# A change to a kernel

A Trainium2 kernel in Tile for eight cores. Each change is traced through the code before it is run; then its result is given, and at the end why.

## The inputs

From the reference program:

~~~python
D_MODEL = 1024
BATCH = 1
SEQ = 512
DEPTH = 1
SSD_EXPAND = 2
SSD_D_INNER = SSD_EXPAND * D_MODEL
SSD_HEAD_DIM = 64
SSD_HEADS = SSD_D_INNER // SSD_HEAD_DIM
SSD_GROUPS = 4
SSD_HEADS_PER_GROUP = SSD_HEADS // SSD_GROUPS
SSD_STATE = 128
SSD_CONV = 4
SSD_CHUNK = 128
SSD_BC = SSD_GROUPS * SSD_STATE
SSD_XBC = SSD_D_INNER + 2 * SSD_BC
SSD_IN = SSD_D_INNER + SSD_XBC + SSD_HEADS
SGU_WIDTH = D_MODEL
SGU_GROUPS = 8
SGU_GROUP_DIM = SGU_WIDTH // SGU_GROUPS
SGU_CHUNK = 128
SGU_IN = 2 * SGU_WIDTH
N_BRANCH = 2
GATE_IN = N_BRANCH * D_MODEL
IN_COLS = SSD_IN + SGU_IN + GATE_IN
MIX_WIDTH = SSD_D_INNER + SGU_WIDTH
D_FF = 2816
FFN_CONV = 3
NORM_EPS = 1e-6
LN_EPS = 1e-5
kernel_name = "hybrid_ssd_sgu_convffn_block"
~~~

The reference program's inputs, by name, type and shape, before any split over the cores:

~~~text
x: bfloat16 [1, 512, 1024]
norm1_w: bfloat16 [1, 1024]
w_in: bfloat16 [1, 1024, 9248]
b_gate: bfloat16 [1, 2048]
conv_a_w: bfloat16 [1, 4, 3072]
conv_a_b: bfloat16 [1, 3072]
dt_bias: bfloat16 [1, 32]
a_log: bfloat16 [1, 32]
d_skip: bfloat16 [1, 32]
ssd_norm_w: bfloat16 [1, 2048]
uv_b: bfloat16 [1, 2048]
v_ln_w: bfloat16 [1, 1024]
v_ln_b: bfloat16 [1, 1024]
w_spatial: bfloat16 [1, 8, 128, 128]
b_spatial: bfloat16 [1, 8, 128]
w_branch: bfloat16 [1, 3072, 1024]
w_out: bfloat16 [1, 1024, 1024]
norm2_w: bfloat16 [1, 1024]
w_up: bfloat16 [1, 1024, 5632]
conv_f_w: bfloat16 [1, 3, 5632]
conv_f_b: bfloat16 [1, 5632]
w_down: bfloat16 [1, 2816, 1024]
final_norm_w: bfloat16 [1024]
~~~

## The kernel

This version passes the check below. Parts that the changes do not touch are left out, as marked.

~~~python
from concourse import mybir, bass
import concourse.tile as tile
from concourse.replica_groups import PhysicalAddress, get_dma_mask_from_physical, logical_to_physical_core_id
F32 = mybir.dt.float32
BF = mybir.dt.bfloat16
AF = mybir.ActivationFunctionType
OP = mybir.AluOpType
RG = [list(range(8))]
AX = mybir.AxisListType
def input_shard_spec():
    ax = ("core_a", "core_b", "hbm")
    return {"w_down": (None, ax, None), "w_spatial": (None, ax, None, None), "b_spatial": (None, ax, None)}
def kernel(tc, ins, outs):
    nc = tc.nc
    V, S, G, T, SY = nc.vector, nc.scalar, nc.gpsimd, nc.tensor, nc.sync
    ps_pid = SY.partition_id()
    pg_pid = G.partition_id()
    why = "partition ids are below 8"
    bc_ofs = nc.s_assert_within((ps_pid & 1) * 512 + (ps_pid >> 1) * 128, 0, 896, skip_runtime_bounds_check_because=why)
    gs_g = nc.s_assert_within(pg_pid >> 1, 0, 3, skip_runtime_bounds_check_because=why)
    with tc.sbuf_pool(name="sb", bufs=1) as sb, tc.psum_pool(name="ps", bufs=1) as ps:
        def st(name, shape, dt=BF, tag=None):
            return sb.tile(shape, dt, name=name, tag=tag or name)
        def pt(tag, shape, dt=F32, bufs=1):
            return ps.tile(shape, dt, name=tag, tag=tag, bufs=bufs)
        acc = lambda: pt("acc", [128, 512], F32, 6)
        tpf = lambda: pt("tp", [128, 512], F32, 2)
        tpb = lambda: pt("tp", [128, 1024], BF, 2)
        DEP = mybir.DependencyInfo(mybir.DependencyClass.Sync, mybir.DependencyReason.DATA)
        p, pp = ps_pid, pg_pid
        ET = mybir.EngineType
        with tc.manual_schedule(engines={ET.PE, ET.Activation, ET.DVE, ET.SP, ET.Pool}):
# ... lines 33 to 61 left out
            SY.dma_start(rowsB[0:1, :], ins["uv_b"][0][bass.ds(p * 128, 128)].unsqueeze(0))
            SY.dma_start(rowsB[1:3, :], ins["b_gate"][0][bass.ds(p * 256, 256)].rearrange("(k p) -> k p", p=128))
            wu = st("wu", [128, 8, 128])
            SY.dma_start(wu[:], win[:, :, bass.ds(p * 128 + 5152, 128)])
            SY.dma_start(hb[:, 4:8], ins["d_skip"][0][bass.ds(p * 4, 4)].partition_broadcast(128))
            wsp = st("wsp", [128, 128])
            SY.dma_start(wsp[:], ins["w_spatial"][0, 0])
            SY.dma_start(wz, win[:, :, bass.ds(p * 256, 256)])
            bsp = st("bsp", [1, 128])
            SY.dma_start(bsp[:], ins["b_spatial"][0])
            SY.dma_start(wg, win[:, :, bass.ds(p * 256 + 7200, 256)])
            lnw = st("lnw", [128, 128])
            lnb = st("lnb", [128, 128])
            SY.dma_start(lnw[:], ins["v_ln_w"][0][bass.ds(p * 128, 128)].partition_broadcast(128))
            SY.dma_start(lnb[:], ins["v_ln_b"][0][bass.ds(p * 128, 128)].partition_broadcast(128))
            wb = st("wb", [128, 24, 1024])
            wbr = ins["w_branch"][0].rearrange("(k p) c -> p k c", p=128)
            wo = st("wo", [128, 8, 1024], tag="tO")
            wor = ins["w_out"][0].rearrange("(k p) c -> p k c", p=128)
            TO = [0, 128, 224]
            wup = st("wup", [128, 2, 8, 352], tag="tW")
            wupr = ins["w_up"][0].rearrange("(k p) c -> p k c", p=128)
            wd = st("wd", [128, 3, 1024])
            wdr = ins["w_down"][0]
            chain = []
            def late(out, in_, after=None):
                d = SY.dma_start(out, in_)
                if len(chain) >= 4:
                    tc.add_manual_dep(d.ins, chain[-4].ins.name, DEP, reason="few weight pieces in flight")
                if after is not None:
                    tc.add_manual_dep(d.ins, after.ins.name, DEP, reason="the exchange goes first")
                chain.append(d)
            rowsL = st("rowsL", [32, 128])
            cfx = st("cfx", [4, 2, 352])
            xs64 = st("xs64", [64, 1024])
            for i in list(range(16, 24)):
                late(wb[:, i, :], wbr[:, i, :])
            SY.dma_start(rowsL[0:8, :], ins["norm2_w"][0].rearrange("(k p) -> k p", p=128))
            SY.dma_start(rowsL[8:24, :], ins["ssd_norm_w"][0].rearrange("(k p) -> k p", p=128))
            SY.dma_start(rowsL[24:32, :], ins["final_norm_w"].rearrange("(k p) -> k p", p=128))
            SY.dma_start(cfx[0:3], ins["conv_f_w"][0].rearrange("t (b f) -> t b f", b=2)[:, :, bass.ds(p * 352, 352)])
            SY.dma_start(cfx[3:4], ins["conv_f_b"][0].rearrange("(b f) -> b f", b=2)[:, bass.ds(p * 352, 352)].unsqueeze(0))
            SY.dma_start(xs64[:], x[bass.ds(p * 64, 64), :])
            for i in range(16):
                late(wb[:, i, :], wbr[:, i, :])
            for i in range(4):
                late(wo[:, i, :], wor[:, i, :])
            wz0 = st("wz0", [128, 512])
            V.memset(wz0[:], 0.0)
            ident = st("ident", [128, 128])
            G.memset(ident[:], 0.0)
            G.affine_select(out=ident[:], in_=ident[:], compare_op=OP.not_equal, fill=1.0, base=0,
                            pattern=[[-1, 128]], channel_multiplier=1)
            epsn = st("epsn", [128, 2], F32)
            G.memset(epsn[:, 0:1], 1e-6)
            G.memset(epsn[:, 1:2], 1e-5)
            one1 = st("one1", [128, 1], F32)
            G.memset(one1[:], 1.0)
            nhalf = st("nhalf", [128, 4], F32)
            G.memset(nhalf[:], -0.5)
            ones = st("ones", [128, 128])
            G.memset(ones[:], 1.0)
            identf = st("identf", [128, 128], F32)
            G.tensor_copy(identf[:], ident[:])
            triU = st("triU", [128, 128])
            G.memset(triU[:], 1.0)
            G.affine_select(out=triU[:], in_=triU[:], compare_op=OP.is_ge, fill=0.0, base=0,
                            pattern=[[1, 128]], channel_multiplier=-1)
            triS = st("triS", [128, 128])
            G.memset(triS[:], 1.0)
            G.affine_select(out=triS[:], in_=triS[:], compare_op=OP.is_gt, fill=0.0, base=0,
                            pattern=[[-1, 128]], channel_multiplier=1)
            triL = st("triL", [128, 128])
            G.memset(triL[:], 1.0)
            G.affine_select(out=triL[:], in_=triL[:], compare_op=OP.is_ge, fill=0.0, base=0,
                            pattern=[[-1, 128]], channel_multiplier=1)
            ident2 = st("ident2", [64, 64])
            G.tensor_scalar(ident2[:], ident[0:64, 0:64], 2.0, None, op0=OP.mult)
            xpad = st("xpad", [128, 3, 515])
            G.memset(xpad[:, :, 0:3], 0.0)
            G.memset(wd[0:32, 2, :], 0.0)
            acb = lambda: pt("acc", [128, 1024], BF, 6)
            def warm(n):
                w = tpf()
                for _ in range(n):
                    T.matmul(w[:], lhsT=wz0[:, 0:128], rhs=wz0[:], start=True, stop=True)
            def rsqrt(out, in_, scale, eps):
                S.activation(out, in_, AF.Ln, scale=scale, bias=eps)
                S.activation(out, out, AF.Exp, scale=-0.5)
            warm(4)
            ca_ps = tpb()
            T.transpose(ca_ps[:, 0:8], rowsA[:], ident[0:8, 0:8])
            cA = st("cA", [128, 8], F32)
            V.tensor_copy(cA[:], ca_ps[:, 0:8])
            ss1 = st("ss1", [128, 4], F32)
            r1 = st("r1", [128, 4], F32)
            junk = st("junk", [128, 1024])
            nT = [st("nT%d" % c, [128, 8, 128]) for c in range(4)]
            r1h = st("r1h", [128, 4])
            r1b = st("r1b", [128, 512])
            nS = st("nS", [128, 4, 8, 128], tag="tA")
            def turn_x(c):
                tp = tpb()
                for k in range(8):
                    T.transpose(tp[:, k * 128:(k + 1) * 128], xall[c][:, k * 128:(k + 1) * 128], ident[:])
                V.tensor_tensor(nT[c][:], tp[:].rearrange("p (k t) -> p k t", k=8),
                                cA[:, 0:8].unsqueeze(2).to_broadcast([128, 8, 128]), op=OP.mult)
            def scale_x(c):
                tk = slice(c * 128, (c + 1) * 128)
                (V if c else G).tensor_tensor(nS[:, c], nT[c][:], r1b[:, tk].unsqueeze(1).to_broadcast([128, 8, 128]), op=OP.mult)
            def square_x(c):
                S.activation(junk[:], xall[c][:], AF.Square, accum_out=ss1[:, c:c + 1])
            def stat_x(h):
                sl = slice(2 * h, 2 * h + 2)
                rsqrt(r1[:, sl], ss1[:, sl], 1.0 / 1024, epsn[:, 0:1])
                S.copy(r1h[:, sl], r1[:, sl])
            rbs = {}
            def row_x(h):
                rbs[h] = acc()
                for c in (0, 1):
                    T.matmul(rbs[h][:, c * 128:(c + 1) * 128], lhsT=r1h[:, 2 * h + c:2 * h + c + 1].to_broadcast([128, 128]), rhs=ident[:],
                             start=True, stop=True)
            def col_x(h):
                S.copy(r1b[:, 256 * h:256 * h + 256], rbs[h][:, 0:256])
            square_x(0)
# ... lines 187 to 231 left out
            E = st("E", [128, 4, 4, 128], tag="tE")
            ea = st("ea", [128, 3, 4, 128], tag="tea")
            for i in range(16):
                if i < 8 or i >= 14:
                    V.tensor_scalar(Rr[:, i, :], triU[:], adtf[:, i:i + 1], None, op0=OP.mult)
            def proj(w, o):
                a = acc()
                for k in range(8):
                    T.matmul(a[:].rearrange("p (c t) -> p c t", c=4), lhsT=w[:, k, o:o + 128], rhs=nS[:, :, k, :], start=(k == 0), stop=(k == 7))
                return a
# ... lines 242 to 260 left out
            def dconv(j):
                t = sb.tile([128, 512], F32, name="cva", tag="cva", bufs=3)
                V.tensor_scalar(t[:], xpad[:, j, 3:515], cX[:, j, 3:4], cX[:, j, 4:5], op0=OP.mult, op1=OP.add)
                for i in range(3):
                    V.scalar_tensor_tensor(t[:], xpad[:, j, i:i + 512], cX[:, j, i:i + 1], t[:], op0=OP.mult, op1=OP.add)
                cvt.append(t)
# ... lines 267 to 271 left out
            RR = lambda c: Rr[:, 4 * c:4 * c + 4, :].rearrange("p a b -> p (a b)")
            def decay(c, l, o):
                a = acc()
                T.matmul(a[:], lhsT=l[:], rhs=RR(c), start=True, stop=True)
                S.activation(o.rearrange("p a b -> p (a b)"), a[:], AF.Exp)
# ... lines 277 to 305 left out
            sz = st("sz", [128, 2, 512])
            def zproj(j):
                a = proj(wz, 128 * j)
                S.activation(sz[:, j, :], a[:], AF.Silu)
# ... lines 310 to 312 left out
            with tc.collective(replica_groups=RG, shared_outs=[vall[:], bcx[:]], sems=2) as cc:
# ... lines 314 to 319 left out
                for arm in tc.SwitchCoreId([ET.Pool], n=128):
                    rank = arm.logical % 8
                    at = lambda r: PhysicalAddress.from_phys(logical_to_physical_core_id(arm.logical - rank + r))
                    for r in (rank ^ 1, rank):
                        cc.remote_dma(bcx[:, rank % 2, :], bcm[:], remote_sem=cc.sems[1], pid=at(r).pnc, routing_id=at(r).rid,
                                      dma_engine_mask=get_dma_mask_from_physical(at(rank).phys, at(r).phys))
                    cc.wait_inc(cc.sems[1], sum(bin(get_dma_mask_from_physical(at(r).phys, at(rank).phys)).count("1") for r in (rank ^ 1, rank)),
                                acquire=[bcx[:]])
                cc.wait_inc(cc.sems[0], inc, acquire=[vall[:]])
            for j in range(2):
                S.activation(xbc[:, j, :], cvt[j][:], AF.Silu)
# ... lines 331 to 361 left out
            snd2 = [st("snd2%d" % j, [128, 8, 64]) for j in range(2)]
            def gate(j):
                a = proj(wg, 128 * j)
                S.activation(snd0[:, :, j, :], a[:].rearrange("p (s t) -> p s t", s=8), AF.Tanh, scale=0.5, bias=cB[:, 1 + j:2 + j])
            def a2a(cc, dst, src, recv):
                fl = lambda t: t if len(t.shape) == 3 else t.rearrange("p r a t -> p r (a t)")
                return cc.remote_dma_broadcast_einops(fl(dst[:]), fl(src[:]), remote_sem=recv, rearrange="R p S f -> S p R f")
            rc0 = st("rc0", [128, 8, 2, 64])
            rc1 = st("rc1", [128, 8, 64])
            rc2 = [st("rc2%d" % j, [128, 8, 64]) for j in range(2)]
            def ssd_y(j):
                py = acc()
                T.matmul(py[:], lhsT=dD[:, j, :], rhs=xbc[:, j, :], start=True, stop=False, skip_group_check=True)
                for hh in range(2):
                    for c in range(4):
# ... lines 377 to 379 left out
                        if c > 0:
                            T.matmul(o, lhsT=Sb[:, c - 1, h * 64:(h + 1) * 64], rhs=Ce[:, c - 1, h, :], start=False, stop=True,
                                     skip_group_check=True)
                V.tensor_tensor(snd2[j][:], py[:].rearrange("p (s t) -> p s t", s=8),
                                sz[:, j, :].rearrange("p (s t) -> p s t", s=8), op=OP.mult)
            with tc.collective(replica_groups=RG, shared_outs=[rc0[:], rc1[:], rc2[0][:], rc2[1][:]], sems=4) as cc:
                gate(0)
                bps = tpb()
                for c in range(3):
                    T.transpose(bps[:, c * 128:(c + 1) * 128], bcx[:, 0, c * 128:(c + 1) * 128], ident[:])
                btk = st("btk", [128, 384])
                S.copy(btk[:], bps[:, 0:384])
                pcb = acc()
                for c in range(4):
                    T.matmul(pcb[:, c * 128:(c + 1) * 128], lhsT=bcx[:, 0, c * 128:(c + 1) * 128],
                             rhs=bcx[:, 1, c * 128:(c + 1) * 128], start=True, stop=True)
                cbm = st("cbm", [128, 4, 128])
                V.tensor_tensor(cbm[:], pcb[:].rearrange("p (c l) -> p c l", c=4),
                                triU[:].unsqueeze(1).to_broadcast([128, 4, 128]), op=OP.mult)
                Ce = st("Ce", [128, 3, 4, 128], tag="tce")
                for c in range(1, 4):
                    G.tensor_tensor(Ce[:, c - 1], ea[:, c - 1],
                                    bcx[:, 1, c * 128:(c + 1) * 128].unsqueeze(1).to_broadcast([128, 4, 128]), op=OP.mult)
                M = st("M", [128, 4, 4, 128], tag="tM")
                for c in range(4):
                    V.tensor_tensor(M[:, c], E[:, c], cbm[:, c, :].unsqueeze(1).to_broadcast([128, 4, 128]), op=OP.mult)
                pm = acc()
                T.matmul(pm[:], lhsT=ones[0:1, :], rhs=bsp[:].unsqueeze(1).to_broadcast([1, 4, 128]), start=True, stop=False, skip_group_check=True)
                for c in range(4):
                    T.matmul(pm[:, c * 128:(c + 1) * 128], lhsT=vn[:, c, :], rhs=wcT[:], start=False, stop=True, skip_group_check=True)
                V.tensor_tensor(snd1[:], pm[:].rearrange("p (s t) -> p s t", s=8), u[:].rearrange("p (s t) -> p s t", s=8), op=OP.mult)
                cl_ps = acb()
                T.transpose(cl_ps[:, 0:32], rowsL[:], ident[0:32, 0:32])
                cL = st("cL", [128, 32], F32)
                S.copy(cL[:], cl_ps[:, 0:32])
                cf_ps = acb()
                for i in range(6):
                    T.transpose(cf_ps[:, 4 * i:4 * i + 4], cfx[:, i // 3, TO[i % 3]:TO[i % 3] + 128], ident[0:4, 0:4])
                cF = st("cF", [128, 6, 4], F32)
                S.copy(cF[:], cf_ps[:, 0:24].rearrange("p (i t) -> p i t", i=6))
                dcol = st("dcol", [128, 2], F32)
                hp4 = hb[:, 4:8].rearrange("p (j h) -> p j h", h=2)
# ... lines 422 to 424 left out
                for j in range(2):
                    G.tensor_scalar(dD[:, j, :], ident[:], dcol[:, j:j + 1], None, op0=OP.mult)
                i1 = a2a(cc, rc1, snd1, cc.sems[1])
                Sb = st("Sb", [128, 3, 256])
                for z in range(3):
                    pst = acc()
                    for c in range(z + 1):
                        T.matmul(pst[:, 0:256], lhsT=btk[:, c * 128:(c + 1) * 128],
                                 rhs=xdc[:, (0, 3, 5)[c] + z - c].rearrange("p a b -> p (a b)"), start=(c == 0), stop=(c == z))
                    S.copy(Sb[:, z, :], pst[:, 0:256])
                gate(1)
                S.preload_act_table_set("natural_log_exp_and_others")
                i0 = a2a(cc, rc0, snd0, cc.sems[0])
                ssd_y(0)
                i2 = a2a(cc, rc2[0], snd2[0], cc.sems[2])
                ssd_y(1)
                i3 = a2a(cc, rc2[1], snd2[1], cc.sems[3])
                for d, r, i in ((rc0, 0, i0), (rc1, 1, i1), (rc2[0], 2, i2), (rc2[1], 3, i3)):
                    cc.wait_inc(cc.sems[r], i, acquire=[d[:]])
            pb = acc()
            pa, ph = [acc(), acc()], [acc(), acc()]
            for m in range(8):
                for k in range(8):
                    T.matmul(pb[:, m * 64:(m + 1) * 64], lhsT=wb[:, 16 + k, m * 128:(m + 1) * 128], rhs=rc1[:, k, :],
                             start=(k == 0), stop=(k == 7))
            yw = [st("yw%d" % j, [128, 8, 64]) for j in range(2)]
            sq = [st("sq%d" % j, [128, 8, 64]) for j in range(2)]
            cLy = cL[:, 8:24].rearrange("p (r j) -> p j r", j=2)
            psq = tpf()
            yw_i = []
            for j in range(2):
                yw_i.append(V.tensor_tensor(yw[j][:], rc2[j][:], cLy[:, j].unsqueeze(2).to_broadcast([128, 8, 64]), op=OP.mult))
                S.activation(sq[j][:], rc2[j][:], AF.Square)
            tb = st("tb", [128, 512], F32, tag="vt")
            gate_i = yw_i[1]
            for i in range(4, 8):
                late(wo[:, i, :], wor[:, i, :], gate_i)
            for h in range(2):
                for k in (0, 4):
                    late(wup[:, h, k:k + 4], wupr[:, k:k + 4, bass.ds(p * 352 + 2816 * h, 352)], gate_i)
            late(wd[:, 0:2, :], wdr[0:256, :].rearrange("(k p) c -> p k c", p=128), gate_i)
            late(wd[32:128, 2, :], wdr[256:352, :], gate_i)
            V.scalar_tensor_tensor(tb[:], rc0[:, 4:8].rearrange("p r j t -> p (r j t)"), 1.0, pb[:], op0=OP.add, op1=OP.mult)
            for a in pa + ph:
                T.matmul(a[:, 0:256], lhsT=wz0[0:1, 0:128], rhs=wz0[0:1, 0:256], start=True, stop=False, skip_group_check=True)
            for j in range(2):
                for k in range(8):
                    T.matmul(psq[:, 0:64], lhsT=ones[:], rhs=sq[j][:, k, :], start=(j == 0 and k == 0), stop=(j == 1 and k == 7),
                             skip_group_check=True)
            for j in range(2):
                for m in range(8):
                    for k in range(8):
                        T.matmul(pa[m // 4][:, (m % 4) * 64:(m % 4 + 1) * 64], lhsT=wb[:, 2 * k + j, m * 128:(m + 1) * 128], rhs=yw[j][:, k, :],
                                 start=False, stop=(j == 1 and k == 7), skip_group_check=True)
            for m in range(8):
                T.matmul(ph[m // 4][:, (m % 4) * 64:(m % 4 + 1) * 64], lhsT=xs64[:, m * 128:(m + 1) * 128], rhs=ident2[:], start=False, stop=False,
                         skip_group_check=True)
            ra = st("ra", [128, 64], F32)
            rsqrt(ra[:], psq[:, 0:64], 1.0 / 2048, epsn[:, 0:1])
            ga = st("ga", [128, 8, 64], F32, tag="wv")
            V.scalar_tensor_tensor(ga[:], rc0[:, 0:4].rearrange("p r j t -> p (r j) t"), 1.0, ra[:].unsqueeze(1).to_broadcast([128, 8, 64]),
                                   op0=OP.add, op1=OP.mult)
            ta = st("ta", [128, 2, 256], F32, tag="wu")
            mT = st("mT", [128, 8, 64])
            for h in range(2):
                V.tensor_tensor(ta[:, h], ga[:, 4 * h:4 * h + 4].rearrange("p k t -> p (k t)"), pa[h][:, 0:256], op=OP.mult)
                V.tensor_tensor(mT[:, 4 * h:4 * h + 4].rearrange("p k t -> p (k t)"), ta[:, h], tb[:, 256 * h:256 * h + 256], op=OP.add)
                for m in range(8):
                    for k in range(4 * h, 4 * h + 4):
                        T.matmul(ph[m // 4][:, (m % 4) * 64:(m % 4 + 1) * 64], lhsT=wo[:, k, m * 128:(m + 1) * 128], rhs=mT[:, k, :],
                                 start=False, stop=(k == 7), skip_group_check=True)
            hT = st("hT", [128, 512], F32)
            hw = st("hw", [128, 8, 64], F32, tag="tea")
            n2 = [st("n2%d" % h, [128, 2, 64]) for h in range(4)]
            pq = tpf()
            qn = st("qn", [128, 8, 64])
            for h in range(2):
                S.activation(qn[:, 4 * h:4 * h + 4].rearrange("p k t -> p (k t)"), ph[h][:, 0:256], AF.Square, scale=0.5)
                V.scalar_tensor_tensor(hw[:, 4 * h:4 * h + 4], ph[h][:, 0:256].rearrange("p (k t) -> p k t", k=4), 0.5,
                                       cL[:, 4 * h:4 * h + 4].unsqueeze(2).to_broadcast([128, 4, 64]), op0=OP.mult, op1=OP.mult)
                for k in range(4 * h, 4 * h + 4):
                    T.matmul(pq[:, 0:64], lhsT=ones[:], rhs=qn[:, k, :], start=(k == 0), stop=(k == 7))
            r2 = st("r2", [128, 64], F32)
            rsqrt(r2[:], pq[:, 0:64], 1.0 / 1024, epsn[:, 0:1])
            S.preload_act_table_set("silu_and_others")
            n2a = [st("n2a%d" % h, [128, 8, 2, 64], tag=("xdt", "xdc", "tR", "tD")[h]) for h in range(4)]
            for h in range(4):
                V.tensor_tensor(n2[h][:], hw[:, 2 * h:2 * h + 2], r2[:].unsqueeze(1).to_broadcast([128, 2, 64]), op=OP.mult)
            def ag(cc, dst, src, recv):
                fd = dst[:] if len(dst.shape) == 3 else dst[:].rearrange("p r k t -> p r (k t)")
                fs_ = src[:] if len(src.shape) == 2 else src[:].rearrange("p k t -> p (k t)")
                return cc.remote_dma_broadcast_einops(fd, fs_, remote_sem=recv, repeat="R p f -> S p R f")
            with tc.collective(replica_groups=RG, shared_outs=[t[:] for t in n2a], sems=4) as cc:
                ii = [ag(cc, n2a[h], n2[h], cc.sems[h]) for h in range(4)]
                for h in range(4):
                    cc.wait_inc(cc.sems[h], ii[h], acquire=[n2a[h][:]])
            for h in range(2):
                V.tensor_scalar(hT[:, 256 * h:256 * h + 256], ph[h][:, 0:256], 0.5, None, op0=OP.mult)
            warm(10)
            sa = st("sa", [128, 3, 512], tag="tE")
            act = st("act", [128, 3, 512], tag="tM")
            fa = {}
            oall = [st("oall%d" % h, [64, 8, 512], tag=("tO", "oal1")[h]) for h in range(2)]
            for h in range(2):
                V.memset(oall[h][:], 0.0)
            def up(i, f):
                j, h = i // 2, i % 2
                if f == 0:
                    fa[i] = acc()
                for k in range(2 * f, 2 * f + 2):
                    T.matmul(fa[i][:].rearrange("p (r t) -> p r t", r=8), lhsT=wup[:, h, k, TO[j]:TO[j] + 128], rhs=n2a[f][:, :, k % 2, :],
                             start=(k == 0), stop=(k == 7))
            ft = {}
            def post(i):
                j, h = i // 2, i % 2
                a, f = fa[i], 3 * h + j
                t = ft[i] = sb.tile([128, 512], F32, name="cva", tag="cva", bufs=3)[:]
                S.activation(t, a[:], AF.Identity, scale=cF[:, f, 2:3], bias=cF[:, f, 3:4])
                V.scalar_tensor_tensor(t[:, 1:512], a[:, 0:511], cF[:, f, 1:2], t[:, 1:512], op0=OP.mult, op1=OP.add)
                V.scalar_tensor_tensor(t[:, 2:512], a[:, 0:510], cF[:, f, 0:1], t[:, 2:512], op0=OP.mult, op1=OP.add)
            def glu(j):
                S.activation(sa[:, j, :], ft[2 * j], AF.Silu)
                (V if j == 2 else G).tensor_tensor(act[:, j, :], ft[2 * j + 1], sa[:, j, :], op=OP.mult)
            for f in range(4):
                for i in range(2):
                    up(i, f)
            for i in range(2):
                post(i)
            glu(0)
            for i in range(2, 6):
                for f in range(4):
                    up(i, f)
                post(i)
                if i % 2:
                    glu(i // 2)
            dsa = st("dsa", [128, 4, 8, 2, 64], tag="tA")
            dsn = [dsa[:, h] for h in range(4)]
            drc = [st("drc%d" % h, [128, 8, 2, 64], tag=("xpad", "bcx", "sz", "junk")[h]) for h in range(4)]
            da = {}
            def down(m, ks):
                if ks[0] == 0:
                    da[m] = acc()
                for k in ks:
                    T.matmul(da[m][:], lhsT=wd[:, k, m * 128:(m + 1) * 128], rhs=act[:, k, :], start=(k == 0), stop=(k == 2))
                if ks[-1] == 2:
                    o = dsn[m // 2][:, :, m % 2, :]
                    i_ = da[m][:].rearrange("p (s t) -> p s t", s=8)
                    if m % 2:
                        V.tensor_copy(o, i_)
                    else:
                        S.copy(o, i_)
            h2 = st("h2", [128, 8, 64], F32, tag="tce")
            qf = st("qf", [128, 8, 64])
            hf = st("hf", [128, 8, 64])
            with tc.collective(replica_groups=RG, shared_outs=[t[:] for t in drc], sems=4) as cc:
                for m in range(6):
                    down(m, (0, 1))
                S.preload_act_table_set("natural_log_exp_and_others")
                ii = []
                for m in range(8):
                    down(m, (2,) if m < 6 else (0, 1, 2))
                    if m % 2:
                        ii.append(a2a(cc, drc[m // 2], dsn[m // 2], cc.sems[m // 2]))
                for h in range(4):
                    cc.wait_inc(cc.sems[h], ii[h], acquire=[drc[h][:]])
            pst = tpf()
            pot = tpb()
            def part(h):
                pf = acc()
                for r in range(8):
                    T.matmul(pf[:, 0:128], lhsT=ident[:], rhs=drc[h][:, r].rearrange("p m t -> p (m t)"), start=(r == 0), stop=(r == 7))
                sl = slice(2 * h, 2 * h + 2)
                V.tensor_tensor(h2[:, sl].rearrange("p k t -> p (k t)"), pf[:, 0:128], hT[:, 128 * h:128 * h + 128], op=OP.add)
                S.activation(qf[:, sl], h2[:, sl], AF.Square)
                V.tensor_tensor(hf[:, sl], h2[:, sl], cL[:, 24 + 2 * h:26 + 2 * h].unsqueeze(2).to_broadcast([128, 2, 64]), op=OP.mult)
            def turn(h):
                for k in range(2 * h, 2 * h + 2):
                    T.matmul(pst[0:64, 0:1], lhsT=qf[:, k, :], rhs=ones[:, 0:1], start=(k == 0), stop=(k == 7), skip_group_check=True)
                for k in range(2 * h, 2 * h + 2):
                    T.transpose(pot[0:64, k * 128:(k + 1) * 128], hf[:, k, :], ident[:])
            part(0)
            part(1)
            turn(0)
            part(2)
            turn(1)
            part(3)
            turn(2)
            turn(3)
            rf = st("rf", [64, 1], F32)
            rsqrt(rf[:], pst[0:64, 0:1], 1.0 / 1024, epsn[0:64, 0:1])
            ot = [st("ot%d" % h, [64, 512]) for h in range(2)]
            V.tensor_scalar(ot[0][:], pot[0:64, 0:512], rf[:], None, op0=OP.mult)
            S.activation(ot[1][:], pot[0:64, 512:1024], AF.Copy, scale=rf[:])
            with tc.collective(replica_groups=RG, shared_outs=[oall[0][:], oall[1][:]], sems=2) as cc:
                for arm in tc.SwitchCoreId([ET.Pool], n=128):
                    rank = arm.logical % 8
                    base = arm.logical - rank
                    at = lambda r: PhysicalAddress.from_phys(logical_to_physical_core_id(base + r))
                    mask = lambda r: get_dma_mask_from_physical(at(r).phys, at(0).phys)
                    for h in range(2):
                        cc.remote_dma(oall[h][:, rank, :], ot[h][:], remote_sem=cc.sems[h], pid=at(0).pnc, routing_id=at(0).rid,
                                      dma_engine_mask=mask(rank))
                    if rank == 0:
                        for h in range(2):
                            cc.wait_inc(cc.sems[h], sum(bin(mask(r)).count("1") for r in range(8)), acquire=[oall[h][:]])
            orr = outs[0][0].rearrange("(r p) f -> p r f", p=64)
            for h in range(2):
                SY.dma_start(orr[:, :, 512 * h:512 * h + 512], oall[h][:])
~~~

## The check

Each version is built for the chip and then run in the instruction-level simulator with its race detector on. The run must end, and the outputs must be finite and agree with the reference within bounds. A version can fail by a data race, a semaphore race, a deadlock, NaN or inf, wrong values, a read of memory that it has not written, or a refusal by the build. The simulator fills memory that was never written with NaN and refuses most reads of bytes that still belong to an earlier tile. Tile gives a tile its slot at its first write; tiles of one tag take their slots in the order in which the code first writes them, while other ready work may be reordered; a deadlock over slots is found when the kernel is built.

## Change 1, to the kernel above

~~~diff
--- before.py
+++ after.py
@@ -91,14 +91,15 @@
                 if after is not None:
                     tc.add_manual_dep(d.ins, after.ins.name, DEP, reason="the exchange goes first")
                 chain.append(d)
-            rowsL = st("rowsL", [32, 128])
+            rowsL = st("rowsL", [24, 128])
+            fwb = st("fwb", [128, 128])
             cfx = st("cfx", [4, 2, 352])
             xs64 = st("xs64", [64, 1024])
             for i in list(range(16, 24)):
                 late(wb[:, i, :], wbr[:, i, :])
             SY.dma_start(rowsL[0:8, :], ins["norm2_w"][0].rearrange("(k p) -> k p", p=128))
             SY.dma_start(rowsL[8:24, :], ins["ssd_norm_w"][0].rearrange("(k p) -> k p", p=128))
-            SY.dma_start(rowsL[24:32, :], ins["final_norm_w"].rearrange("(k p) -> k p", p=128))
+            SY.dma_start(fwb[:], ins["final_norm_w"][bass.ds(p * 128, 128)].partition_broadcast(128))
             SY.dma_start(cfx[0:3], ins["conv_f_w"][0].rearrange("t (b f) -> t b f", b=2)[:, :, bass.ds(p * 352, 352)])
             SY.dma_start(cfx[3:4], ins["conv_f_b"][0].rearrange("(b f) -> b f", b=2)[:, bass.ds(p * 352, 352)].unsqueeze(0))
             SY.dma_start(xs64[:], x[bass.ds(p * 64, 64), :])
@@ -140,6 +141,9 @@
             xpad = st("xpad", [128, 3, 515])
             G.memset(xpad[:, :, 0:3], 0.0)
             G.memset(wd[0:32, 2, :], 0.0)
+            oall = [st("oall%d" % q, [128, 8, 130]) for q in range(4)]
+            for q in range(4):
+                G.memset(oall[q][:], 0.0)
             acb = lambda: pt("acc", [128, 1024], BF, 6)
             def warm(n):
                 w = tpf()
@@ -409,9 +413,9 @@
                     T.matmul(pm[:, c * 128:(c + 1) * 128], lhsT=vn[:, c, :], rhs=wcT[:], start=False, stop=True, skip_group_check=True)
                 V.tensor_tensor(snd1[:], pm[:].rearrange("p (s t) -> p s t", s=8), u[:].rearrange("p (s t) -> p s t", s=8), op=OP.mult)
                 cl_ps = acb()
-                T.transpose(cl_ps[:, 0:32], rowsL[:], ident[0:32, 0:32])
-                cL = st("cL", [128, 32], F32)
-                S.copy(cL[:], cl_ps[:, 0:32])
+                T.transpose(cl_ps[:, 0:24], rowsL[:], ident[0:24, 0:24])
+                cL = st("cL", [128, 24], F32)
+                S.copy(cL[:], cl_ps[:, 0:24])
                 cf_ps = acb()
                 for i in range(6):
                     T.transpose(cf_ps[:, 4 * i:4 * i + 4], cfx[:, i // 3, TO[i % 3]:TO[i % 3] + 128], ident[0:4, 0:4])
@@ -462,16 +466,17 @@
             for h in range(2):
                 for k in (0, 4):
                     late(wup[:, h, k:k + 4], wupr[:, k:k + 4, bass.ds(p * 352 + 2816 * h, 352)], gate_i)
-            late(wd[:, 0:2, :], wdr[0:256, :].rearrange("(k p) c -> p k c", p=128), gate_i)
-            late(wd[32:128, 2, :], wdr[256:352, :], gate_i)
             V.scalar_tensor_tensor(tb[:], rc0[:, 4:8].rearrange("p r j t -> p (r j t)"), 1.0, pb[:], op0=OP.add, op1=OP.mult)
             for a in pa + ph:
                 T.matmul(a[:, 0:256], lhsT=wz0[0:1, 0:128], rhs=wz0[0:1, 0:256], start=True, stop=False, skip_group_check=True)
+            def square_sum():
+                for j in range(2):
+                    for k in range(8):
+                        T.matmul(psq[:, 0:64], lhsT=ones[:], rhs=sq[j][:, k, :], start=(j == 0 and k == 0), stop=(j == 1 and k == 7),
+                                 skip_group_check=True)
             for j in range(2):
-                for k in range(8):
-                    T.matmul(psq[:, 0:64], lhsT=ones[:], rhs=sq[j][:, k, :], start=(j == 0 and k == 0), stop=(j == 1 and k == 7),
-                             skip_group_check=True)
-            for j in range(2):
+                if j:
+                    square_sum()
                 for m in range(8):
                     for k in range(8):
                         T.matmul(pa[m // 4][:, (m % 4) * 64:(m % 4 + 1) * 64], lhsT=wb[:, 2 * k + j, m * 128:(m + 1) * 128], rhs=yw[j][:, k, :],
@@ -493,7 +498,8 @@
                     for k in range(4 * h, 4 * h + 4):
                         T.matmul(ph[m // 4][:, (m % 4) * 64:(m % 4 + 1) * 64], lhsT=wo[:, k, m * 128:(m + 1) * 128], rhs=mT[:, k, :],
                                  start=False, stop=(k == 7), skip_group_check=True)
-            hT = st("hT", [128, 512], F32)
+            hT = st("hT", [128, 8, 64])
+            hx = st("hx", [128, 8, 64])
             hw = st("hw", [128, 8, 64], F32, tag="tea")
             n2 = [st("n2%d" % h, [128, 2, 64]) for h in range(4)]
             pq = tpf()
@@ -514,19 +520,18 @@
                 fd = dst[:] if len(dst.shape) == 3 else dst[:].rearrange("p r k t -> p r (k t)")
                 fs_ = src[:] if len(src.shape) == 2 else src[:].rearrange("p k t -> p (k t)")
                 return cc.remote_dma_broadcast_einops(fd, fs_, remote_sem=recv, repeat="R p f -> S p R f")
-            with tc.collective(replica_groups=RG, shared_outs=[t[:] for t in n2a], sems=4) as cc:
+            for h in range(2):
+                V.tensor_scalar(hT[:, 4 * h:4 * h + 4].rearrange("p k t -> p (k t)"), ph[h][:, 0:256], 0.5, None, op0=OP.mult)
+            with tc.collective(replica_groups=RG, shared_outs=[t[:] for t in n2a + [hx]], sems=5) as cc:
                 ii = [ag(cc, n2a[h], n2[h], cc.sems[h]) for h in range(4)]
+                i4 = a2a(cc, hx, hT, cc.sems[4])
                 for h in range(4):
                     cc.wait_inc(cc.sems[h], ii[h], acquire=[n2a[h][:]])
-            for h in range(2):
-                V.tensor_scalar(hT[:, 256 * h:256 * h + 256], ph[h][:, 0:256], 0.5, None, op0=OP.mult)
+                cc.wait_inc(cc.sems[4], i4, acquire=[hx[:]])
             warm(10)
             sa = st("sa", [128, 3, 512], tag="tE")
             act = st("act", [128, 3, 512], tag="tM")
             fa = {}
-            oall = [st("oall%d" % h, [64, 8, 512], tag=("tO", "oal1")[h]) for h in range(2)]
-            for h in range(2):
-                V.memset(oall[h][:], 0.0)
             def up(i, f):
                 j, h = i // 2, i % 2
                 if f == 0:
@@ -535,13 +540,14 @@
                     T.matmul(fa[i][:].rearrange("p (r t) -> p r t", r=8), lhsT=wup[:, h, k, TO[j]:TO[j] + 128], rhs=n2a[f][:, :, k % 2, :],
                              start=(k == 0), stop=(k == 7))
             ft = {}
+            posts = []
             def post(i):
                 j, h = i // 2, i % 2
                 a, f = fa[i], 3 * h + j
                 t = ft[i] = sb.tile([128, 512], F32, name="cva", tag="cva", bufs=3)[:]
                 S.activation(t, a[:], AF.Identity, scale=cF[:, f, 2:3], bias=cF[:, f, 3:4])
                 V.scalar_tensor_tensor(t[:, 1:512], a[:, 0:511], cF[:, f, 1:2], t[:, 1:512], op0=OP.mult, op1=OP.add)
-                V.scalar_tensor_tensor(t[:, 2:512], a[:, 0:510], cF[:, f, 0:1], t[:, 2:512], op0=OP.mult, op1=OP.add)
+                posts.append(V.scalar_tensor_tensor(t[:, 2:512], a[:, 0:510], cF[:, f, 0:1], t[:, 2:512], op0=OP.mult, op1=OP.add))
             def glu(j):
                 S.activation(sa[:, j, :], ft[2 * j], AF.Silu)
                 (V if j == 2 else G).tensor_tensor(act[:, j, :], ft[2 * j + 1], sa[:, j, :], op=OP.mult)
@@ -550,6 +556,8 @@
                     up(i, f)
             for i in range(2):
                 post(i)
+            late(wd[:, 0:2, :], wdr[0:256, :].rearrange("(k p) c -> p k c", p=128), posts[0])
+            late(wd[32:128, 2, :], wdr[256:352, :], posts[0])
             glu(0)
             for i in range(2, 6):
                 for f in range(4):
@@ -557,76 +565,61 @@
                 post(i)
                 if i % 2:
                     glu(i // 2)
-            dsa = st("dsa", [128, 4, 8, 2, 64], tag="tA")
-            dsn = [dsa[:, h] for h in range(4)]
-            drc = [st("drc%d" % h, [128, 8, 2, 64], tag=("xpad", "bcx", "sz", "junk")[h]) for h in range(4)]
+            dsa = st("dsa", [128, 4, 8, 128], tag="tA")
+            drc = [st("drc%d" % q, [128, 8, 128], tag=("xpad", "bcx", "sz", "junk")[q]) for q in range(4)]
+            fin = [st("fin%d" % q, [128, 130]) for q in range(4)]
             da = {}
-            def down(m, ks):
-                if ks[0] == 0:
-                    da[m] = acc()
-                for k in ks:
-                    T.matmul(da[m][:], lhsT=wd[:, k, m * 128:(m + 1) * 128], rhs=act[:, k, :], start=(k == 0), stop=(k == 2))
-                if ks[-1] == 2:
-                    o = dsn[m // 2][:, :, m % 2, :]
-                    i_ = da[m][:].rearrange("p (s t) -> p s t", s=8)
-                    if m % 2:
-                        V.tensor_copy(o, i_)
-                    else:
-                        S.copy(o, i_)
-            h2 = st("h2", [128, 8, 64], F32, tag="tce")
-            qf = st("qf", [128, 8, 64])
-            hf = st("hf", [128, 8, 64])
-            with tc.collective(replica_groups=RG, shared_outs=[t[:] for t in drc], sems=4) as cc:
-                for m in range(6):
-                    down(m, (0, 1))
+            def down(q, ks):
+                for e in range(2):
+                    if ks[0] == 0:
+                        da[q, e] = acc()
+                    for k in ks:
+                        T.matmul(da[q, e][:], lhsT=act[:, k, q * 128:(q + 1) * 128], rhs=wd[:, k, e * 512:(e + 1) * 512],
+                                 start=(k == 0), stop=(k == 2))
+                    if ks[-1] == 2:
+                        o = dsa[:, q, 4 * e:4 * e + 4].rearrange("p s d -> p (s d)")
+                        if e:
+                            V.tensor_copy(o, da[q, e][:])
+                        else:
+                            S.copy(o, da[q, e][:])
+            def total(q):
+                pf = tpf()
+                T.matmul(pf[:, 0:128], lhsT=hx[:, 2 * q:2 * q + 2].rearrange("p s t -> p (s t)"), rhs=ident[:], start=True, stop=False)
+                for r in range(8):
+                    T.matmul(pf[:, 0:128], lhsT=ident[:], rhs=drc[q][:, r, :], start=False, stop=(r == 7))
+                S.activation(junk2[:], pf[:, 0:128], AF.Square, accum_out=fin[q][:, 128:130].bitcast(F32))
+                V.tensor_tensor(fin[q][:, 0:128], pf[:, 0:128], fwb[:], op=OP.mult)
+            junk2 = st("junk2", [128, 128])
+            so = st("so", [128, 4], F32)
+            og = st("og", [128, 4, 1024], tag="tO")
+            with tc.collective(replica_groups=RG, shared_outs=[t[:] for t in drc + oall], sems=8) as cc:
+                def collect(qs):
+                    for arm in tc.SwitchCoreId([ET.Pool], n=128):
+                        rank = arm.logical % 8
+                        at = lambda r: PhysicalAddress.from_phys(logical_to_physical_core_id(arm.logical - rank + r))
+                        mask = lambda r: get_dma_mask_from_physical(at(r).phys, at(0).phys)
+                        for q in qs:
+                            cc.remote_dma(oall[q][:, rank, :], fin[q][:], remote_sem=cc.sems[4 + q], pid=at(0).pnc, routing_id=at(0).rid,
+                                          dma_engine_mask=mask(rank))
+                        if rank == 0:
+                            for q in qs:
+                                cc.wait_inc(cc.sems[4 + q], sum(bin(mask(r)).count("1") for r in range(8)), acquire=[oall[q][:]])
+                for q in range(3):
+                    down(q, (0, 1))
                 S.preload_act_table_set("natural_log_exp_and_others")
                 ii = []
-                for m in range(8):
-                    down(m, (2,) if m < 6 else (0, 1, 2))
-                    if m % 2:
-                        ii.append(a2a(cc, drc[m // 2], dsn[m // 2], cc.sems[m // 2]))
-                for h in range(4):
-                    cc.wait_inc(cc.sems[h], ii[h], acquire=[drc[h][:]])
-            pst = tpf()
-            pot = tpb()
-            def part(h):
-                pf = acc()
-                for r in range(8):
-                    T.matmul(pf[:, 0:128], lhsT=ident[:], rhs=drc[h][:, r].rearrange("p m t -> p (m t)"), start=(r == 0), stop=(r == 7))
-                sl = slice(2 * h, 2 * h + 2)
-                V.tensor_tensor(h2[:, sl].rearrange("p k t -> p (k t)"), pf[:, 0:128], hT[:, 128 * h:128 * h + 128], op=OP.add)
-                S.activation(qf[:, sl], h2[:, sl], AF.Square)
-                V.tensor_tensor(hf[:, sl], h2[:, sl], cL[:, 24 + 2 * h:26 + 2 * h].unsqueeze(2).to_broadcast([128, 2, 64]), op=OP.mult)
-            def turn(h):
-                for k in range(2 * h, 2 * h + 2):
-                    T.matmul(pst[0:64, 0:1], lhsT=qf[:, k, :], rhs=ones[:, 0:1], start=(k == 0), stop=(k == 7), skip_group_check=True)
-                for k in range(2 * h, 2 * h + 2):
-                    T.transpose(pot[0:64, k * 128:(k + 1) * 128], hf[:, k, :], ident[:])
-            part(0)
-            part(1)
-            turn(0)
-            part(2)
-            turn(1)
-            part(3)
-            turn(2)
-            turn(3)
-            rf = st("rf", [64, 1], F32)
-            rsqrt(rf[:], pst[0:64, 0:1], 1.0 / 1024, epsn[0:64, 0:1])
-            ot = [st("ot%d" % h, [64, 512]) for h in range(2)]
-            V.tensor_scalar(ot[0][:], pot[0:64, 0:512], rf[:], None, op0=OP.mult)
-            S.activation(ot[1][:], pot[0:64, 512:1024], AF.Copy, scale=rf[:])
-            with tc.collective(replica_groups=RG, shared_outs=[oall[0][:], oall[1][:]], sems=2) as cc:
-                for arm in tc.SwitchCoreId([ET.Pool], n=128):
-                    rank = arm.logical % 8
-                    base = arm.logical - rank
-                    at = lambda r: PhysicalAddress.from_phys(logical_to_physical_core_id(base + r))
-                    mask = lambda r: get_dma_mask_from_physical(at(r).phys, at(0).phys)
-                    for h in range(2):
-                        cc.remote_dma(oall[h][:, rank, :], ot[h][:], remote_sem=cc.sems[h], pid=at(0).pnc, routing_id=at(0).rid,
-                                      dma_engine_mask=mask(rank))
-                    if rank == 0:
-                        for h in range(2):
-                            cc.wait_inc(cc.sems[h], sum(bin(mask(r)).count("1") for r in range(8)), acquire=[oall[h][:]])
-            orr = outs[0][0].rearrange("(r p) f -> p r f", p=64)
-            for h in range(2):
-                SY.dma_start(orr[:, :, 512 * h:512 * h + 512], oall[h][:])
+                for q in range(4):
+                    down(q, (2,) if q < 3 else (0, 1, 2))
+                    ii.append(a2a(cc, drc[q], dsa[:, q], cc.sems[q]))
+                for g in range(2):
+                    qs = (2 * g, 2 * g + 1)
+                    for q in qs:
+                        cc.wait_inc(cc.sems[q], ii[q], acquire=[drc[q][:]])
+                        total(q)
+                    collect(qs)
+            for q in range(4):
+                r = so[:, q:q + 1]
+                V.tensor_reduce(r, oall[q][:, :, 128:130].bitcast(F32).rearrange("p r o -> p (r o)"), axis=AX.X, op=OP.add)
+                rsqrt(r, r, 1.0 / 1024, epsn[:, 0:1])
+                V.tensor_scalar(og[:, q].rearrange("p (r d) -> p r d", r=8), oall[q][:, :, 0:128], r, None, op0=OP.mult)
+                SY.dma_start(outs[0][0][q * 128:(q + 1) * 128, :], og[:, q])
~~~

### Trace

1. Hunks in order.
 - `rowsL` becomes [24,128]; `fwb` [128,128] is loaded from `final_norm_w` at `p * 128`.
 - Four `oall` tiles [128,8,130] get early Pool memsets.
 - `cL` becomes 24 columns.
 - The `wd` loads move behind `posts[0]`.
 - The `psq` matmuls move between the two `pa` passes.
 - `hT` becomes bf16 [128,8,64], is written before the collective, and is exchanged into `hx` on `cc.sems[4]`; the old `oall` tiles (tags `tO`, `oal1`) go.
 - `post` records its last instruction.
 - `down` is transposed to tokens on partitions; `total` replaces `part`/`turn`.
 - One collective with 8 semaphores holds both exchanges; the tail scales and stores through `og` (tag `tO`).

2. `rowsL` and `cL`. Rows 0:8 and 8:24 are both still loaded, so `T.transpose(cl_ps[:, 0:24], rowsL[:], ident[0:24, 0:24])` reads only written rows and gives [128,24]. The remaining printed readers take `cL[:, 8:24]` and `cL[:, 4 * h:4 * h + 4]`, at most column 23. The reader at 24 and above was in `part`, which is gone.

3. `oall` early. Each tile is 8*130*2 = 2080 bytes in its own slot, fully memset on Pool. Could a peer write before the memset? `shared_outs=[t[:] for t in drc + oall]` lists the tiles at the collective that receives into them, so the memset is a prior access of a declared destination. Ranks 1 to 7 later read these zeros, which are written bytes.

4. `square_sum`. `psq` belongs to `tp` (2 slots). Its first write now falls after the j=0 `pa` pass, but no other `tp` tile is first written between: the next is `pq`. Run: at j=1, sixteen matmuls, start at j=0,k=0 and stop at j=1,k=7. Its bank differs from the `pa` and `ph` banks, so its `start` clears none of their bits; the Trainium skill's PSUM page limits that clear to one bank. `rsqrt(ra[:], psq[:, 0:64]...)` still follows.

5. `wd` timing. `late(..., posts[0])` sits after `post(0)` and `post(1)`, so `posts[0]` exists. SP waits there for a DVE instruction that needs `n2a` and `wup`; the `wup` loads were issued earlier on SP. Nothing before `down` needs `wd`, so no cycle closes. Rows 32:128 of slice 2 come from the DMA and 0:32 from the Pool memset: every lhsT/rhs row is defined, and the zeros cancel the overlap of `TO` 224.

6. `hT` and `hx`. `hT[:, k, t]` is 0.5*`ph`, feature k*128+p, for the sender's 64 tokens. The rearrangement `"R p S f -> S p R f"` puts block S of sender R into `hx[:, R, :]` on core S. Core s thus holds feature block s for tokens 64R+t. Both APs are [128,8,64]. `cc.sems[4]` is within `sems=5` and is waited with `i4`, acquiring `hx`. `ph` is computed before the V reads.

7. `down`. For q=0, e=0: lhsT `act[:, k, 0:128]`, rhs `wd[:, k, 0:512]`, output 128 tokens by 512 columns, 2048 bytes, one bank. First loop q=0..2 takes 2*3 = 6 `acc` slots, exactly the six. Second loop: q=0 finishes k=2 and evacuates both; q=1 and q=2 likewise; q=3 takes slots freed by q=0. The evacuations on S and V precede any `total` work on those queues. No slot deadlock arises.

8. `dsa` and `drc`. `dsa[:, q, 4e:4e+4]` is 512 contiguous elements, column 128s+d. `a2a(cc, drc[q], dsa[:, q], ...)` sends block s to core s; both are 3-D [128,8,128]. `drc` needs 2048 bytes: `xpad` has 3*515*2 = 3090 and `junk` has 2048. Printed readers of those old tiles precede, and `drc` appears in `shared_outs`. Token order agrees: `act` columns are 64r+t from `p (r t)`, and q takes 128 of them, matching `hx[:, 2q:2q+2]`.

9. `total(q)`. lhsT `hx` [128 features,128 tokens] against `ident` gives tokens by features; the eight identity matmuls add `drc[q][:, r, :]`. Flags: start on the first, stop at r=7. `fwb` runs over features along the free axis with value `p * 128 + d`, which is this core's block. `pf` alternates over two `tp` slots. S writes `fin[q][:, 128:130]`, byte 256, four bytes, aligned for fp32; V writes bytes 0 to 255. Together all 260 bytes are written. `junk2` is created before the first call and only S writes it. S and V both read one `pf` bank, and Tile orders same-bank accesses.

10. Does the Pool order hang? Each core issues all four `a2a` sends, then waits sems 0 and 1, sends `fin[0]` and `fin[1]`; rank 0 then waits sems 4 and 5, then 2 and 3. A peer needs rank 0 only for `drc` sends, already issued for q=0..3. So rank 0's wait on sem 4 is met by all eight `fin[0]` sends, itself included; the expected total sums the same `mask(r)` that each sender uses. Each of the eight semaphores serves one tile, so no wait can be met by another's increments. The DMA page's warning about sharing one semaphore between transfers in flight applies to 4+q, but only the full sum is waited for.

11. Tail. `oall[q][:, :, 128:130].bitcast(F32)` has offset 256 bytes and row step 260, both multiples of 4; regrouping with a size-1 dim leaves 8 values at a step of 65. Reduction is fp32 into `so`, then rsqrt with 1/1024. On ranks 1 to 7 the sum is 0, and eps keeps Ln finite. Multiplying 0 stays 0. `r` is a [128,1] fp32 scalar. `og` is 8192 bytes in `tO`, where `wo` held 16384 and was last read before `hT`. Output rows q*128.. by column 128r+d match the reference layout.

12. Do fp32 sums carried inside a bf16 tile suffer? `remote_dma` copies bf16 to bf16, so no cast changes bits. Some low halves will look like bf16 NaN patterns (about one in 256), yet arithmetic reads them only through the fp32 view, and `oall[q][:, :, 0:128]` excludes them. Whether a finiteness test looks at raw DMA data as bf16 is not visible here; that is the residual risk.

13. Accuracy: the residual `hT`, previously fp32, is rounded to bf16 once, as is `fin`; both roundings are of the same kind as `dsa`. Space: the added `oall`, `hx`, `fin`, `fwb`, `junk2` are offset by the loss of `oal1`, `ot`, `qf`, `hf` and half of `hT`, so growth is nil or slightly negative.

14. Forecast: no fault was found in order, layout or counts. The riskiest new access is rank 0's reading of `oall`, closed by the per-q `cc.wait_inc(cc.sems[4 + q], ..., acquire=[oall[q][:]])`. The left-out part of `ssd_y` does not bear on it. A pass is expected, with NaN patterns in the packed sums as the main doubt.

Verdict before the run: it passes the check (chance of passing: 66 in 100).

### Result

The version produced NaN or inf.

~~~text
concourse.bass_interp.WorkerFailure: Worker process crashed during simulation: 2 (exit code 1), 4 (exit code 1), 5 (exit code 1), 6 (exit code 1), 7 (exit code 1), 8 (exit code 1)
Worker 2 raised bass_rust.NonfiniteError: fin0_1561 has 2 nan elements, 0.01201923076923077%
(The other workers' errors are in this exception's `raised`, and on stderr.)
~~~

## Trying a fix

Step 12 named this doubt. Worker 2 reports `fin0_1561` with 2 nan elements; 2/(128*130) is the printed 0.0120 percent. The other workers' errors are not shown. A low half of the fp32 sum in columns 128:130 can be a bf16 NaN pattern; fp32 tiles cure `fin` and `oall`.

~~~diff
--- before.py
+++ after.py
@@ -142,5 +142,5 @@
             G.memset(xpad[:, :, 0:3], 0.0)
             G.memset(wd[0:32, 2, :], 0.0)
-            oall = [st("oall%d" % q, [128, 8, 130]) for q in range(4)]
+            oall = [st("oall%d" % q, [128, 8, 65], F32) for q in range(4)]
             for q in range(4):
                 G.memset(oall[q][:], 0.0)
@@ -568,5 +568,5 @@
             dsa = st("dsa", [128, 4, 8, 128], tag="tA")
             drc = [st("drc%d" % q, [128, 8, 128], tag=("xpad", "bcx", "sz", "junk")[q]) for q in range(4)]
-            fin = [st("fin%d" % q, [128, 130]) for q in range(4)]
+            fin = [st("fin%d" % q, [128, 65], F32) for q in range(4)]
             da = {}
             def down(q, ks):
@@ -588,6 +588,6 @@
                 for r in range(8):
                     T.matmul(pf[:, 0:128], lhsT=ident[:], rhs=drc[q][:, r, :], start=False, stop=(r == 7))
-                S.activation(junk2[:], pf[:, 0:128], AF.Square, accum_out=fin[q][:, 128:130].bitcast(F32))
-                V.tensor_tensor(fin[q][:, 0:128], pf[:, 0:128], fwb[:], op=OP.mult)
+                S.activation(junk2[:], pf[:, 0:128], AF.Square, accum_out=fin[q][:, 64:65])
+                V.tensor_tensor(fin[q][:].bitcast(BF)[:, 0:128], pf[:, 0:128], fwb[:], op=OP.mult)
             junk2 = st("junk2", [128, 128])
             so = st("so", [128, 4], F32)
@@ -620,6 +620,6 @@
             for q in range(4):
                 r = so[:, q:q + 1]
-                V.tensor_reduce(r, oall[q][:, :, 128:130].bitcast(F32).rearrange("p r o -> p (r o)"), axis=AX.X, op=OP.add)
+                V.tensor_reduce(r, oall[q][:, :, 64:65].rearrange("p r o -> p (r o)"), axis=AX.X, op=OP.add)
                 rsqrt(r, r, 1.0 / 1024, epsn[:, 0:1])
-                V.tensor_scalar(og[:, q].rearrange("p (r d) -> p r d", r=8), oall[q][:, :, 0:128], r, None, op0=OP.mult)
+                V.tensor_scalar(og[:, q].rearrange("p (r d) -> p r d", r=8), oall[q][:].bitcast(BF)[:, :, 0:128], r, None, op0=OP.mult)
                 SY.dma_start(outs[0][0][q * 128:(q + 1) * 128, :], og[:, q])
~~~

Each pair of finite bf16 values viewed as fp32 takes its exponent from the upper value, so it is finite; column 64 is a true fp32 sum. Rows stay 260 bytes, so space, offsets and counts do not change. The new risk is the narrowing `bitcast(BF)`, above all on the three-dimensional `oall`. A second fault in the tail, which the message shows was not reached in worker 2, remains possible but less likely. Chance of passing: 82 in 100.

The patched version passed the check.

The pass bears out that the check objected to packed sums counted as bf16 values. The message names only `fin0`; whether `oall` would have been refused too is not shown. The patched version was not run on a chip. It moves the same 260 bytes per row: bf16 products in bytes 0 to 255, the fp32 sum in 256 to 259. It therefore quiets the check rather than altering the data, and gives up no overlap, order or precision. A bf16 sum in `fin` would have changed the data.

## Why change 1 failed

The message and the pass with the same bytes show that the checker counted the bytes of `fin` as bf16 values, 128 × 130 of them. They do not tell whether it goes by the tile's declared dtype or by the dtype of the access, here the send of `fin[q][:]`: the patch changes both. The upper half of a packed sum is finite; only the lower half is arbitrary. Before the change nothing was packed: the sum stayed in `pst`, and `rf` was declared `F32`.

Only the simulator's checker objects, and a chip would meet no fault here: source and destination of the send are both bf16, so by the Trainium skill's DMA page there is no cast, and the sum is read only through the fp32 view.

The trace in hindsight. Step 12 reached the mechanism and then left it as "the residual risk", saying that a finiteness test on raw data "is not visible here". The check's own wording lists "NaN or inf" among the faults without limiting it to the outputs, so an intermediate tile can fall under it. The step also stopped at its rate of one in 256 without counting chances: 128 partitions × 4 tiles = 512 low halves per core and 4096 over eight cores, so about 16 NaN are expected. If the checker tests such tiles, that makes the failure close to certain, and step 14 should have forecast a failure by NaN or inf.

Step 10 misread the waits. It has each core "then waits sems 0 and 1" and rank 0 stop in order. By default `cc.wait_inc` executes nothing and holds no engine; later reads and writes of the acquired buffers wait. Its conclusion of no hang survives, since no core's `a2a` sends need anything from the `fin` exchange, and the patched version keeps the same waits and passes. The run showed no second fault.

To carry over. When a change packs fp32 values into a bf16 tile through `bitcast(F32)`, check whether any access touches those bytes under the tile's own dtype, and multiply the NaN rate of the low halves by the number of values stored.
